# A multi-branch sequence block: attention, gated recurrence, Fourier mixing and feed-forward

A Trainium2 kernel in raw Bass, and a series of changes to it. Each change is traced through the code, then its result is given.

Weights arrive as a stream of `[P, CHUNK]` chunks in the order of `stream_plan`; the sync engine loads them into four `raw` slots, and the scalar and Pool engines split each into a high part in `whi` and a low part in `wlo`. Each `take` call uses the chunk at index `prog.chunk`, and the tensor engine forms products from high and low parts in PSUM banks that the scalar and vector engines empty. Every instruction issued through `Engine.do` increments a counting semaphore and waits on the counts of the events it lists. `loop_of` turns a described body into a hardware loop, where counts become functions of the pass index and `last` gives the newest event marked under a name, which is the previous pass's where this pass has not marked it yet. The branches of a layer are projected from the same hidden state, gated, merged and added into `resid`.

## The inputs

The reference program's inputs, by name, type and shape:

~~~text
x: float32 [1, 512, 1024]
mem: float32 [1, 256, 1024]
g_mix: float32 [1, 1024]
w_in: float32 [1, 1024, 11272]
b_if: float32 [1, 8]
b_gate: float32 [1, 3072]
conv_w: float32 [1, 4, 2048]
conv_b: float32 [1, 2048]
ml_norm_g: float32 [1, 1024]
g_mem: float32 [1, 1024]
w_mem_kv: float32 [1, 1024, 2048]
q_norm_g: float32 [1, 256]
k_norm_g: float32 [1, 256]
w_sb_proj: float32 [1, 1024, 1024]
w_ml_proj: float32 [1, 1024, 1024]
w_x_proj: float32 [1, 1024, 1024]
w_out: float32 [1, 1024, 1024]
g_mlp: float32 [1, 1024]
w_ff1: float32 [1, 1024, 4096]
w_ff2: float32 [1, 4096, 1024]
c_2: float32 [1, 1024]
ctx_2: float32 [1, 256, 1024]
c_ctx_2: float32 [1024]
w_mod_2: float32 [1, 1024, 6144]
b_mod_2: float32 [1, 6144]
norm1_g_2: float32 [1, 1024]
norm2_g_2: float32 [1, 1024]
w_in_2: float32 [1, 1024, 6144]
pool_w_2: float32 [1, 4, 64, 64]
pool_scale_2: float32 [1, 256]
hyena_conv_w_2: float32 [1, 3, 768]
hyena_conv_b_2: float32 [1, 768]
hyena_filt_w1_2: float32 [1, 33, 64]
hyena_filt_b1_2: float32 [1, 64]
hyena_filt_w2_2: float32 [1, 64, 64]
hyena_filt_b2_2: float32 [1, 64]
hyena_filt_w3_2: float32 [1, 64, 1024]
hyena_filt_b3_2: float32 [1, 1024]
hyena_freq_2: float32 [1, 64]
hyena_skip_2: float32 [1, 2, 256]
na_rpb_2: float32 [1, 4, 15, 31]
w_branch_2: float32 [1, 4, 256, 1024]
w_out_2: float32 [1, 1024, 1024]
ffn_w_up_2: float32 [1, 1024, 5632]
ffn_conv_w_2: float32 [1, 3, 2816]
ffn_conv_b_2: float32 [1, 2816]
ffn_w_down_2: float32 [1, 2816, 1024]
final_norm_g_2: float32 [1024]
~~~

## The kernel

This version passes the check below. Parts that the changes do not touch are left out, as marked.

~~~python
from contextlib import ExitStack
import numpy as np
import concourse.bass as bass
from concourse import mybir
F32 = mybir.dt.float32
F32R = mybir.dt.float32r
ALU = mybir.AluOpType
ACT = mybir.ActivationFunctionType
AX = mybir.AxisListType.X
P = 128
D = 1024
KT = D // P
S = 512
TT = S // P
M = 256
MT = M // P
EPS = 1e-6
SB_HEADS, SB_HD = 8, 128
ML_HEADS, ML_HD = 4, 256
X_HEADS, X_HD = 4, 256
FF_TILES = 4 * D // P
MIX = 256
GATES2 = 4
NA_HEADS, NA_HD = 4, 64
GRID = 64
ROWS = S // GRID
FFN = 2816
FFN_TILES = FFN // P
NEG = -1e30
CHUNK = 1024
SLOTS = 4
LEAD = SLOTS - 1
COLS = [("g_mix", 8), ("b_gate", 24), ("conv_w", 64), ("conv_b", 16), ("ml_norm_g", 8), ("g_mem", 8),
# ... lines 34 to 37 left out
COL_AT, NCOLS = {}, 0
# ... lines 39 to 41 left out
CONSTS = ["ident", "ones", "neg_ones", "neg_lower", "keep_before", "hide_not_before", "hide_after",
          "sel0", "sel1", "sel2", "sel3"]
TWO_PI = 6.283185307179586
TWO_PI_PARTS = (6.28125, 0.0019350051879882812, TWO_PI - 6.28125 - 0.0019350051879882812)
ROUND = 1.5 * 2.0 ** 23
PI_BELOW = 3.1415925
class Counter:
    def __init__(self, sem, step=1):
        self.sem, self.step, self.n = sem, step, 0
class Event:
    def __init__(self, counter, k, loop=None, per=None):
        self.counter, self.k, self.loop, self.per = counter, k, loop, per
    def value(self, j, loop, back=0):
        if self.loop is None:
            return self.k
        per = self.loop.per[self.counter] if self.per is None else self.per
        if self.loop is not loop:
            return self.k + per * (self.loop.n - 1)
        if isinstance(j, int):
            return self.k + per * (j - back)
        return j * per + (self.k - per * back)
    def reached(self, loop, back=0):
        per = self.loop.per[self.counter] if self.loop and self.per is None else self.per or 0
        if self.loop is not None and self.loop is not loop:
            return self.k + per * (self.loop.n - 1)
        return self.k - per * back
class Last:
    def __init__(self, event, pending=None, name=None):
        self.event, self.pending, self.name = event, pending, name
class Loop:
    def __init__(self, prog, n, chunks):
        self.prog, self.n, self.chunks = prog, n, chunks
        self.bodies, self.per, self.base, self.marks, self.heads = {}, {}, {}, {}, {}
class Engine:
    def __init__(self, prog, sem):
        self.prog, self.steps, self.counter = prog, [], Counter(sem)
    def do(self, emit, *waits, counter=None):
        counter = counter or self.counter
        loop = self.prog.loop
        event = self.prog.count(counter)
        for w in waits:
            if isinstance(w, Last) and w.pending and w.event is not None:
                loop.heads.setdefault(self, []).append(w.event)
            elif loop and isinstance(w, Event) and w.loop is not loop:
                loop.heads.setdefault(self, []).append(w)
        if loop:
            waits = [w for w in waits if isinstance(w, Last) or w.loop is loop]
        def step(e, j):
            newest = {}
            for w in waits:
                back = 0
                if isinstance(w, Last):
                    if w.pending:
                        if w.name not in w.pending.marks:
                            continue
                        back, w = 1, w.pending.marks[w.name]
                    elif w.event is None:
                        continue
                    else:
                        w = w.event
                value, at = w.value(j, loop, back), w.reached(loop, back)
                if w.counter not in newest or at > newest[w.counter][0]:
                    newest[w.counter] = at, value
            for c, (_, value) in newest.items():
                if not isinstance(value, int) or value > 0:
                    e.wait_ge(c.sem, value)
            emit(e, j).then_inc(counter.sem, counter.step)
        (loop.bodies.setdefault(self, []) if loop else self.steps).append(step)
        return event
    def run(self, e):
        for s in self.steps:
            s(e, 0)
class Program:
    def __init__(self):
        self.loop, self.marks, self.chunk = None, {}, 0
    def count(self, counter):
        loop = self.loop
        if loop is None:
            counter.n += counter.step
            return Event(counter, counter.n)
        loop.base.setdefault(counter, counter.n)
        loop.per[counter] = loop.per.get(counter, 0) + counter.step
        return Event(counter, loop.base[counter] + loop.per[counter], loop)
    def mark(self, name, event):
        (self.loop.marks if self.loop else self.marks)[name] = event
        return event
    def last(self, name):
        if self.loop is None:
            return Last(self.marks.get(name))
        if name in self.loop.marks:
            return Last(self.loop.marks[name])
        return Last(self.marks.get(name), pending=self.loop, name=name)
    def loop_of(self, n, chunks, describe):
        if n == 0:
            return
        loop = self.loop = Loop(self, n, chunks)
        first = self.chunk
        describe()
        assert self.chunk == first + chunks and chunks % SLOTS == 0
        self.chunk = first + chunks * n
        self.loop = None
        for counter, per in loop.per.items():
            counter.n = loop.base[counter] + per * n
        self.marks.update(loop.marks)
        for engine, body in loop.bodies.items():
            def run(e, _, body=body, engine=engine):
                heads = {}
                for w in loop.heads.get(engine, []):
                    heads[w.counter] = max(heads.get(w.counter, 0), w.value(0, None))
                for c, value in heads.items():
                    if value > 0:
                        e.wait_ge(c.sem, value)
                if n == 1:
                    for s in body:
                        s(e, 0)
                else:
                    with e.Fori(0, n) as j:
                        for s in body:
                            s(e, j)
            engine.steps.append(run)
class Machine:
    def __init__(self, nc, total_chunks, stream):
        self.nc, self.prog, self.total, self.stream, self.loaded = nc, Program(), total_chunks, stream, 0
        sem = nc.alloc_semaphore
        self.pe, self.act, self.dve = (Engine(self.prog, sem(n)) for n in ("pe_done", "act_done", "dve_done"))
        self.pool, self.sp = (Engine(self.prog, sem(n)) for n in ("pool_done", "sp_done"))
        self.raw_in = [Counter(sem(f"raw_in{s}"), 16) for s in range(SLOTS)]
        self.hi_split, self.lo_split, self.used = (Counter(sem(n)) for n in ("hi_split", "lo_split", "chunk_used"))
        self.base = -(-nc.sbuf_base // 32) * 32 if isinstance(nc.sbuf_base, int) else 16896
        at = self.place
        self.raw = [at(f"raw{s}", 4 * s, [P, CHUNK]) for s in range(SLOTS)]
        self.whi = [at(f"whi{s}", 16 + 4 * s, [P, CHUNK], F32R) for s in range(SLOTS)]
        self.wlo = [at(f"wlo{s}", 32 + 4 * s, [P, CHUNK], F32R) for s in range(SLOTS)]
        self.bank = [nc.alloc_psum_tensor(f"bank{b}", [P, 512], F32) for b in range(8)]
    def place(self, name, kib, shape, dtype=F32):
        return self.nc.alloc_sbuf_tensor_at(name, shape, dtype, offset=self.base + int(kib * 1024))
    def chunk_event(self, counter, c):
        loop = self.prog.loop
        return Event(counter, c + 1, loop, loop.chunks if loop else 0) if loop else Event(counter, c + 1)
    def split_high(self, c):
        loop, slot = self.prog.loop, c % SLOTS
        raw = Event(self.raw_in[slot], 16 * (c // SLOTS + 1), loop, 16 * loop.chunks // SLOTS if loop else None)
        self.act.do(lambda e, j: e.activation(self.whi[slot][:], self.raw[slot][:], ACT.Copy),
                    raw, self.chunk_event(self.used, c - SLOTS), counter=self.hi_split)
    def take(self, matmuls, *waits):
        c, slot = self.prog.chunk, self.prog.chunk % SLOTS
        self.prog.chunk += 1
        if self.prog.loop or c + LEAD < self.total:
            self.split_high(c + LEAD)
        return self.pe.do(lambda e, j: matmuls(e, j, self.whi[slot], self.wlo[slot]),
                          self.chunk_event(self.lo_split, c), *waits, counter=self.used)
    def start_stream(self):
        for c in range(LEAD):
            self.split_high(c)
        def low_parts(e, _):
            with e.Fori(0, self.total // SLOTS) as j:
                for s in range(SLOTS):
                    e.wait_ge(self.hi_split.sem, j * SLOTS + (s + 1))
                    i = e.tensor_tensor(self.wlo[s][:], self.raw[s][:], self.whi[s][:].bitcast(F32), ALU.subtract)
                    i.then_inc(self.lo_split.sem, 1)
        self.pool.steps.append(low_parts)
    def load_chunks(self, upto):
        first, upto = self.loaded, min(upto, self.total)
        while self.loaded < min(SLOTS, upto) or (self.loaded < upto and self.loaded % SLOTS):
            c, s = self.loaded, self.loaded % SLOTS
            def one(e, _, c=c, s=s):
                if c >= SLOTS:
                    e.wait_ge(self.lo_split.sem, c - SLOTS + 1)
                e.dma_start(self.raw[s][:], self.stream[c]).then_inc(self.raw_in[s].sem, 16)
            self.sp.steps.append(one)
            self.loaded += 1
        rounds = (upto - self.loaded) // SLOTS
        if rounds > 0:
            def many(e, _, first=self.loaded, rounds=rounds):
                with e.Fori(0, rounds) as j:
                    for s in range(SLOTS):
                        e.wait_ge(self.lo_split.sem, j * SLOTS + (first - SLOTS + s + 1))
                        e.dma_start(self.raw[s][:], self.stream[j * SLOTS + (first + s)]).then_inc(self.raw_in[s].sem, 16)
            self.sp.steps.append(many)
            self.loaded += rounds * SLOTS
        while self.loaded < upto:
            c, s = self.loaded, self.loaded % SLOTS
            def one(e, _, c=c, s=s):
                e.wait_ge(self.lo_split.sem, c - SLOTS + 1)
                e.dma_start(self.raw[s][:], self.stream[c]).then_inc(self.raw_in[s].sem, 16)
            self.sp.steps.append(one)
            self.loaded += 1
    def fetch(self, name, dst, src, *waits):
        self.load_chunks(self.prog.chunk + SLOTS)
        return self.sp.do(lambda e, j: e.dma_start(dst, src), *waits, counter=Counter(self.nc.alloc_semaphore(name), 16))
    def bank_free(self, b):
        return self.prog.last(f"bank{b} free")
    def free_bank(self, b, event):
        self.prog.mark(f"bank{b} free", event)
    def product_tile(self, b, hi, lo, *waits, kts=KT, cols=S, at=0, n=None):
        def mm(e, j, whi, wlo):
            out = self.bank[b][:, 0:cols]
            for k in range(kts):
                w = slice(k * P, (k + 1) * P)
                e.matmul(out, whi[:, w], hi[:, k, 0:cols], start=(k == 0), stop=False)
                e.matmul(out, whi[:, w], lo[:, k, 0:cols], start=False, stop=False)
                i = e.matmul(out, wlo[:, w], hi[:, k, 0:cols], start=False, stop=(k == kts - 1))
            return i
        return self.take(mm, self.bank_free(b), *waits)
    def product_rows(self, banks, hi, lo, k0, nk, width, total_k, *waits):
        def mm(e, j, whi, wlo):
            for t, b in enumerate(banks):
# ... lines 249 to 256 left out
        if k0 == 0:
            waits = (*waits, *(self.bank_free(b) for b in banks))
        return self.take(mm, *waits)
    def split(self, hi, lo, src, *waits):
        a = self.act.do(lambda e, j: e.activation(hi(j), src(j), ACT.Copy), *waits)
        return self.dve.do(lambda e, j: e.tensor_tensor(lo(j), src(j), hi(j).bitcast(F32), ALU.subtract), a)
def program(nc, t):
# ... lines 264 to 270 left out
    C = {n: consts[:, i, :] for i, n in enumerate(CONSTS)}
    ident, ones = C["ident"], C["ones"]
    epsc = small[:, 255:256]
    def col(name, i=0):
        return cols[:, COL_AT[name] + i:COL_AT[name] + i + 1]
# ... lines 276 to 308 left out
    def dve_now():
        return Event(dve.counter, dve.counter.n)
    def act_now():
        return Event(act.counter, act.counter.n)
    def pe_now():
        return Event(pe.counter, pe.counter.n)
    def used_now():
        return Event(m.used, m.used.n)
# ... lines 317 to 326 left out
    tm2 = place("sb_tm2", 167, [P, 1280])
    def tiles_to(dst, scale, hi, lo, base=0, cols_=S, count=SLOTS):
        for u in range(count):
            b = prog.chunk % 4
            w = m.product_tile(b, hi, lo, h_ready, cols=cols_)
            ev = act.do(lambda e, j, u=u, b=b: e.activation(dst[:, j * SLOTS + (u + base), 0:cols_], bank[b][:, 0:cols_], ACT.Copy, scale=scale), w)
            m.free_bank(b, ev)
    def rows_to(hi, lo, width, toks, store):
        nk = CHUNK // width
        for k0 in range(0, KT, nk):
            w = m.product_rows(list(range(toks)), hi, lo, k0, nk, width, KT, h_ready)
        for tt in range(toks):
            m.free_bank(tt, store(tt, bank[tt][:, 0:width], w))
# ... lines 340 to 345 left out
    CUT = [0, 512, 896, 1152, 1280]
    kst = place("sb_kst", 172, [P, S])
    vst = place("sb_vst", 174, [P, TT, P])
    def span(c):
        return slice(CUT[c], CUT[c + 1])
    def diag(c):
        return slice(CUT[c], CUT[c] + P)
# ... lines 353 to 370 left out
            def sums(e, j, c=c):
                out = bank[4 + c]
                e.matmul(out[:, 0:P], ident, C["hide_not_before"], start=False, stop=False, skip_group_check=True)
                for jj in range(c, TT):
                    i = e.matmul(out[:, (jj - c) * P:S - P * c], C["neg_lower"] if jj == c else C["neg_ones"], spl[:, span(jj)],
                                 start=False, stop=(jj == TT - 1), skip_group_check=True)
                return i
# ... lines 378 to 408 left out
    def colj(name, i):
        return cols[:, bass.ds(i + COL_AT[name], 1)]
# ... lines 411 to 453 left out
    def out_gate_tiles():
        for u in range(SLOTS):
            b = prog.chunk % 4
            w = m.product_tile(b, hhi, hlo, h_ready)
            m.free_bank(b, act.do(lambda e, j, u=u, b=b: e.activation(mo[:, j * SLOTS + u, :], bank[b][:], ACT.Sigmoid), w, sb_done))
# ... lines 459 to 468 left out
    a = act.do(lambda e, j: e.activation(r_t[:], r_f[:], ACT.Abs), f1, i1)
    a = act.do(lambda e, j: e.activation(r_t[:], r_t[:], ACT.Exp, scale=-1.0), a)
    a = act.do(lambda e, j: e.activation(r_t[:], r_t[:], ACT.Ln, bias=1.0), a)
    x = dve.do(lambda e, j: e.scalar_tensor_tensor(r_f[:], r_f[:], 0.0, r_t[:], ALU.min, ALU.subtract), a)
    x1 = dve.do(lambda e, j: e.memset(r_a[:], 1.0), conv_done)
    x = dve.do(lambda e, j: e.tensor_tensor_scan(r_t[:], r_a[:], r_f[:], 0.0, ALU.mult, ALU.add), x, x1)
    x = dve.do(lambda e, j: e.tensor_tensor(r_i[:], r_i[:], r_t[:], ALU.subtract), x)
    x = dve.do(lambda e, j: e.tensor_tensor_scan(r_f[:], r_a[:], r_i[:], 0.0, ALU.mult, ALU.max), x)
    x = dve.do(lambda e, j: e.tensor_tensor(r_t[:], r_t[:], r_f[:], ALU.add), x)
    acol = small[:, 0:16].rearrange("p (t h) -> p t h", t=TT)
    gcol = small[:, 16:32].rearrange("p (t h) -> p t h", t=TT)
    for tt in range(TT):
        ta = pe.do(lambda e, j, tt=tt: e.transpose(bank[4][:, tt * P:(tt + 1) * P], r_i[:, tt * P:(tt + 1) * P], ident), x, m.bank_free(4))
        tg = pe.do(lambda e, j, tt=tt: e.transpose(bank[5][:, tt * P:(tt + 1) * P], r_t[:, tt * P:(tt + 1) * P], ident), x, m.bank_free(5))
    ac = act.do(lambda e, j: e.activation(acol, bank[4][:].rearrange("p (t c) -> p t c", t=TT)[:, :, 0:ML_HEADS], ACT.Copy), tg)
    m.free_bank(4, ac)
    gc = act.do(lambda e, j: e.activation(gcol, bank[5][:].rearrange("p (t c) -> p t c", t=TT)[:, :, 0:ML_HEADS], ACT.Exp, scale=-1.0), tg)
    m.free_bank(5, gc)
    ml_in = act_now()
    ssq = small[:, 32:48]
    den = small[:, 48:52]
    rden = small[:, 52:56]
    def ml_head():
# ... lines 492 to 496 left out
            def scores(e, j, c=c):
                for k in range(2):
                    i = e.matmul(bank[4 + c][:, 0:S - P * c], kst2[:, k, c * P:(c + 1) * P], mq[:, j * 2 + k, c * P:S],
                                 start=(k == 0), stop=(k == 1))
                return i
# ... lines 502 to 510 left out
                                                          bias=small[:, bass.ds(j + c * 4, 1)]))
        mark("dg read", a)
        m.free_bank(3, a)
        for c in range(TT):
            x = dve.do(lambda e, j, c=c: e.scalar_tensor_tensor(pmat[:, span(c)], bank[4 + c][:, 0:S - P * c], ML_HD ** -0.5, wgt[:, span(c)],
                                                                ALU.mult, ALU.mult), sc, a, last("pmat read"))
        mark("wgt read", x)
        for i in range(TT):
            def sums(e, j, i=i):
                for c in range(i + 1):
                    at = CUT[c] + (i - c) * P
                    ins = e.matmul(bank[4 + i][:, 0:ML_HD + 1], pmat[:, at:at + P], mv[:, c, j, :], start=(c == 0), stop=(c == i))
                return ins
            n = pe.do(sums, x, onescol)
            d = act.do(lambda e, j, i=i: e.activation(den[:, i:i + 1], bank[4 + i][:, ML_HD:ML_HD + 1], ACT.Abs), n, last("den read"))
            d = dve.do(lambda e, j, i=i: e.tensor_scalar(den[:, i:i + 1], den[:, i:i + 1], small[:, bass.ds(j + (16 + i * 4), 1)], None, ALU.max), d, gc)
            d = dve.do(lambda e, j, i=i: e.reciprocal(rden[:, i:i + 1], den[:, i:i + 1]), d, last("rden read"))
            a = act.do(lambda e, j, i=i: e.activation(hm[:, j, i, :], bank[4 + i][:, 0:ML_HD], ACT.Copy, scale=rden[:, i:i + 1]), d, ks)
            m.free_bank(4 + i, a)
            a2 = act.do(lambda e, j, i=i: e.activation(hst[:, i, :], hm[:, j, i, :], ACT.Square, accum_out=small[:, bass.ds(j + (32 + i * 4), 1)]), a, last("hst read"))
        mark("rden read", a)
        mark("den read", d)
        mark("hst read", a2)
        mark("pmat read", n)
    prog.loop_of(ML_HEADS, 0, ml_head)
    a = act.do(lambda e, j: e.activation(ssq, ssq, ACT.Sqrt, bias=epsc, scale=1.0 / ML_HD), act_now())
    rms = dve.do(lambda e, j: e.reciprocal(ssq, ssq), a)
    v_read = pe_now()
    def ml_out():
        for i in range(TT):
            x = dve.do(lambda e, j, i=i: e.tensor_scalar(hst[:, i, :], hm[:, j, i, :], small[:, bass.ds(j + (32 + i * 4), 1)], None, ALU.mult),
                       rms, last("hst turned"))
        for c in range(2):
            def turn(e, j, c=c):
                for i in range(TT):
                    ins = e.transpose(bank[4 + c][:, i * P:(i + 1) * P], hst[:, i, c * P:(c + 1) * P], ident)
                return ins
            tr = pe.do(turn, x, m.bank_free(4 + c))
            y = dve.do(lambda e, j, c=c: e.scalar_tensor_tensor(rows[c][:], bank[4 + c][:], colj("ml_norm_g", j * 2 + c), mo[:, j * 2 + c, :],
                                                                ALU.mult, ALU.mult), tr, v_read, last(f"row{c} read"))
            m.free_bank(4 + c, y)
            mark(f"row{c} read", m.split(lambda j, c=c: mhi[:, j * 2 + c, :], lambda j, c=c: mlo[:, j * 2 + c, :], lambda j, c=c: rows[c][:], y))
        mark("hst turned", tr)
# ... lines 554 to 559 left out
    xv = place("x_v", 136, [P, MT, D])
    xq = place("x_q", 144, [P, KT, S])
    xhi, xlo = place("x_yhi", 144, [P, KT, S], F32R), place("x_ylo", 160, [P, KT, S], F32R)
    xsq = place("x_sq", 176, [P, 2, S])
    xqst = place("x_qst", 180, [P, 2, S])
    xvst = place("x_vst", 184, [P, MT, X_HD])
    xp = place("x_p", 186, [P, TT, M])
    xpt = place("x_pt", 190, [P, MT, S])
# ... lines 568 to 571 left out
    mem_ready = dve_now()
    def mem_tiles(dst, hi, lo, ready, scale=None):
        for u in range(SLOTS):
            b = prog.chunk % 4
            w = m.product_tile(b, hi, lo, ready, cols=M)
            m.free_bank(b, act.do(lambda e, j, u=u, b=b: e.activation(dst[:, j * SLOTS + u, :], bank[b][:, 0:M], ACT.Copy), w, ml_done))
    prog.loop_of(2, SLOTS, lambda: mem_tiles(xk, memhi, memlo, mem_ready))
    def mem_rows():
        for k0 in range(0, KT, 2):
            w = m.product_rows([0, 1], memhi, memlo, k0, 2, 512, KT, mem_ready)
        for tt in range(MT):
            m.free_bank(tt, act.do(lambda e, j, tt=tt: e.activation(xv[:, tt, bass.ds(j * 512, 512)], bank[tt][:], ACT.Copy), w, ml_done))
    prog.loop_of(2, SLOTS, mem_rows)
    prog.loop_of(2, SLOTS, lambda: tiles_to(xq, 1.0, hhi, hlo))
    xq_done = act_now()
    gqk = small[:, 64:66]
    x = dve.do(lambda e, j: e.tensor_tensor(gqk, cols[:, COL_AT["q_norm_g"]:COL_AT["q_norm_g"] + 2],
                                            cols[:, COL_AT["k_norm_g"]:COL_AT["k_norm_g"] + 2], ALU.mult))
    gqk_set = dve.do(lambda e, j: e.tensor_scalar(gqk, gqk, X_HD ** -0.5, None, ALU.mult), x)
    def x_norms():
        a = act.do(lambda e, j: e.activation(xsq[:, :, 0:M], xk[:, bass.ds(j * 2, 2), :], ACT.Square), xq_done, last("xsq read"))
        def over_head(e, j):
            for k in range(2):
                i = e.matmul(bank[4][:, 0:M], ones, xsq[:, k, 0:M], start=(k == 0), stop=(k == 1))
            return i
        s_ = pe.do(over_head, a, m.bank_free(4))
        a = act.do(lambda e, j: e.activation(xr[:, 0:M], bank[4][:, 0:M], ACT.Sqrt, bias=epsc, scale=1.0 / X_HD), s_, last("xr read"))
        m.free_bank(4, a)
        x = dve.do(lambda e, j: e.reciprocal(xr[:, 0:M], xr[:, 0:M]), a)
# ... lines 601 to 605 left out
        def columns(e, j):
            for tt in range(TT):
                for k in range(2):
                    i = e.matmul(bank[5][:, tt:tt + 1], xsq[:, k, tt * P:(tt + 1) * P], ones[:, 0:1], start=(k == 0), stop=(k == 1))
            return i
# ... lines 611 to 620 left out
            def logits(e, j, tt=tt):
                for k in range(2):
                    i = e.matmul(bank[4 + tt][:, 0:M], xqst[:, k, tt * P:(tt + 1) * P], xk[:, j * 2 + k, :], start=(k == 0), stop=(k == 1))
                return i
# ... lines 625 to 638 left out
            def turn(e, j, mt=mt):
                for tt in range(TT):
                    i = e.transpose(bank[4 + mt][:, tt * P:(tt + 1) * P], xp[:, tt, mt * P:(mt + 1) * P], ident)
                return i
# ... lines 643 to 647 left out
            def out(e, j, c=c):
                for mt in range(MT):
                    i = e.matmul(bank[6 + c][:], xvst[:, mt, c * P:(c + 1) * P], xpt[:, mt, :], start=(mt == 0), stop=(mt == MT - 1))
                return i
# ... lines 652 to 658 left out
    mixhi, mixlo = place("mixhi", 104, [P, KT, S], F32R), place("mixlo", 120, [P, KT, S], F32R)
    def split_all(hi, lo, src, n, *waits):
        def body():
            m.split(lambda j: hi[:, j, :], lambda j: lo[:, j, :], lambda j: src[:, j, :], *waits)
        prog.loop_of(n, 0, body)
        return dve_now()
    mix_ready = split_all(mixhi, mixlo, resid, KT, dve_now(), x_done)
    got_x = m.fetch("in_x_again", resid[:], t["xT"], mix_ready)
    def add_tiles(hi, lo, ready, *waits):
        for u in range(SLOTS):
            b = prog.chunk % 4
            w = m.product_tile(b, hi, lo, ready)
            m.free_bank(b, dve.do(lambda e, j, u=u, b=b: e.tensor_tensor(resid[:, j * SLOTS + u, :], bank[b][:], resid[:, j * SLOTS + u, :], ALU.add),
                                  w, *waits))
    prog.loop_of(2, SLOTS, lambda: add_tiles(mixhi, mixlo, mix_ready, got_x))
    out_done = used_now()
# ... lines 675 to 677 left out
    HALF = FF_TILES // 2
# ... lines 679 to 681 left out
    def up_tiles(ready, free):
        for u in range(SLOTS):
            b, p = prog.chunk % 4, u % 2
            w = m.product_tile(b, hhi, hlo, ready)
            a = act.do(lambda e, j, b=b, p=p: e.activation(fr[p][:], bank[b][:], ACT.Relu), w, last(f"fr{p} read"))
            m.free_bank(b, a)
            x = dve.do(lambda e, j, p=p: e.tensor_tensor(ft[p][:], fr[p][:], fr[p][:], ALU.mult), a, last(f"ft{p} read"))
            mark(f"fr{p} read", x)
            mark(f"ft{p} read", m.split(lambda j, u=u: uhi[:, j * SLOTS + u, :], lambda j, u=u: ulo[:, j * SLOTS + u, :], lambda j, p=p: ft[p][:], x, free))
    def down(hi, lo, nk, ready, finish):
        for n in range(nk // 2):
            def mm(e, j, whi, wlo, n=n):
                for o in range(4):
                    for kk in range(2):
                        k, w = 2 * n + kk, slice((kk * 4 + o) * P, (kk * 4 + o + 1) * P)
                        e.matmul(bank[o][:], whi[:, w], hi[:, k, :], start=(k == 0), stop=False)
                        e.matmul(bank[o][:], whi[:, w], lo[:, k, :], start=False, stop=False)
                        i = e.matmul(bank[o][:], wlo[:, w], hi[:, k, :], start=False, stop=(k == nk - 1))
                return i
# ... lines 701 to 720 left out
    def mod_tiles():
        for u in range(SLOTS):
            b = prog.chunk % 4
            def mm(e, j, whi, wlo, b=b):
                for k in range(KT):
                    w = slice(k * P, (k + 1) * P)
                    e.matmul(bank[b][:, 0:4], whi[:, w], crhs[:, k, :], start=(k == 0), stop=False, skip_group_check=True)
                    i = e.matmul(bank[b][:, 0:2], wlo[:, w], crhs[:, k, 0:2], start=False, stop=(k == KT - 1), skip_group_check=True)
                return i
            w = m.take(mm, m.bank_free(b), c_ready)
            m.free_bank(b, dve.do(lambda e, j, u=u, b=b: e.tensor_reduce(mod[:, j * SLOTS + u, :], bank[b][:, 0:4].rearrange("p (s w) -> p w s", s=2), AX, ALU.add), w))
# ... lines 732 to 749 left out
    kr, ks_ = place("hy_kr", 138, [P, TT, 512]), place("hy_ks", 146, [P, TT, 512])
    kt_ = place("hy_kt", 196, [P, 512])
    got = [m.fetch(f"in_f{i}", dst, t[src], ff_done) for i, (dst, src) in enumerate(
        ((feats[:], "feats"), (fw1[:], "filt_w1"), (fw2[:], "filt_w2"), (fw3[:], "filt_w3"), (window[:], "window")))]
    one_row = dve.do(lambda e, j: e.memset(fh2[64:65, :], 1.0), ff_done)
    def sine(dst, ps, bias, *waits):
        f = cols[0:64, COL_AT["freq"]:COL_AT["freq"] + 1]
        x = dve.do(lambda e, j: e.tensor_scalar(fa[:], ps, bias, f, ALU.add, ALU.mult), *waits)
        x = dve.do(lambda e, j: e.tensor_scalar(fb[:], fa[:], 1.0 / TWO_PI, ROUND, ALU.mult, ALU.add), x)
        x = dve.do(lambda e, j: e.tensor_scalar(fb[:], fb[:], -ROUND, None, ALU.add), x)
        for part in TWO_PI_PARTS:
            x = dve.do(lambda e, j, part=part: e.scalar_tensor_tensor(fa[:], fb[:], -part, fa[:], ALU.mult, ALU.add), x)
        x = dve.do(lambda e, j: e.tensor_scalar(fa[:], fa[:], PI_BELOW, -PI_BELOW, ALU.min, ALU.max), x)
        return act.do(lambda e, j: e.activation(dst, fa[:], ACT.Sin), x)
    p1 = pe.do(lambda e, j: e.matmul(bank[4][0:64, :], fw1[:], feats[:], start=True, stop=True), got[0], got[1], m.bank_free(4))
# ... lines 765 to 785 left out
    for o in range(2):
        a = act.do(lambda e, j, o=o: e.activation(fnorm[:, o * MIX:(o + 1) * MIX], bank[6 + o][:, 0:MIX], ACT.Copy), n)
        x = dve.do(lambda e, j, o=o: e.scalar_tensor_tensor(fnorm[:, o * MIX:(o + 1) * MIX], bank[6 + o][:, MIX:2 * MIX], EPS,
                                                            fnorm[:, o * MIX:(o + 1) * MIX], ALU.add, ALU.add), a)
        m.free_bank(6 + o, x)
    inv = dve.do(lambda e, j: e.reciprocal(fnorm[:], fnorm[:]), x)
    hf = filt[:].rearrange("p t (o d c) -> p t o d c", o=2, d=2)
    z0 = None
    for o in range(2):
        z0 = dve.do(lambda e, j, o=o: e.memset(filt[0:1, 0, o * 512 + MIX:(o + 1) * 512], 0.0), n, filt_made)
    for tt in range(TT):
        for o in range(2):
            cs = slice(o * MIX, (o + 1) * MIX)
            fo, ba = slice(o * 512, o * 512 + MIX), slice(o * 512 + MIX, (o + 1) * 512)
            x = dve.do(lambda e, j, tt=tt, cs=cs, fo=fo, ba=ba: e.tensor_tensor(psum_[:, tt, cs], filt[:, tt, fo], filt[:, tt, ba], ALU.add), z0)
            x = dve.do(lambda e, j, tt=tt, cs=cs, fo=fo, ba=ba: e.tensor_tensor(pdif[:, tt, cs], filt[:, tt, fo], filt[:, tt, ba], ALU.subtract), z0)
    m.split(lambda j: fsh[:], lambda j: fsl[:], lambda j: psum_[:], x)
    sd = m.split(lambda j: fdh[:], lambda j: fdl[:], lambda j: pdif[:], x)
    def spectrum(dst, hi, lo):
        for n in range(2):
            def mm(e, j, whi, wlo, n=n):
                for f in range(2):
                    for k in range(TT):
                        w = slice((f * TT + k) * P, (f * TT + k + 1) * P)
                        e.matmul(bank[2 * n + f][:], whi[:, w], hi[:, k, :], start=(k == 0), stop=False)
                        e.matmul(bank[2 * n + f][:], whi[:, w], lo[:, k, :], start=False, stop=False)
                        i = e.matmul(bank[2 * n + f][:], wlo[:, w], hi[:, k, :], start=False, stop=(k == TT - 1))
                return i
            w = m.take(mm, sd, *[m.bank_free(2 * n + f) for f in range(2)])
            for f in range(2):
                m.free_bank(2 * n + f, dve.do(lambda e, j, n=n, f=f: e.tensor_tensor(dst[:, 2 * n + f, :], bank[2 * n + f][:], kt_[:], ALU.mult), w, kn_set))
    kn_set = act.do(lambda e, j: e.activation(kt_[:], fnorm[:], ACT.Copy, scale=1.0 / S), inv)
    spectrum(kr, fsh, fsl)
    spectrum(ks_, fdh, fdl)
    spectra = dve_now()
    ctx = place("ctx", 104, [P, KT, M])
    chi, clo = place("ctxhi", 112, [P, KT, M], F32R), place("ctxlo", 120, [P, KT, M], F32R)
    kctx = place("kctx", 198.25, [P, 2, M])
    vctx = place("vctx", 200.25, [P, MT, MIX])
    sqc = [place(f"sqc{i}", 128 + i, [P, M]) for i in range(2)]
    got_ctx = m.fetch("in_ctx", ctx[:], t["ctxT"], spectra, used_now())
    spec_done = used_now()
    norm(ctx, M, chi, clo, lambda k: gsc[:, 8 + k:9 + k], lambda k: mod[:, SH1 + k, 1:2], sqc, place("rc", 130, [P, M]), got_ctx, mod_ready)
    ctx_ready = dve_now()
    for i in range(2):
        b = prog.chunk % 4
        w = m.product_tile(b, chi, clo, ctx_ready, cols=M)
        m.free_bank(b, act.do(lambda e, j, i=i, b=b: e.activation(kctx[:, i, :], bank[b][:, 0:M], ACT.Copy), w))
    for k0 in (0, 4):
        w = m.product_rows([0, 1], chi, clo, k0, 4, MIX, KT, ctx_ready)
    for tt in range(MT):
        m.free_bank(tt, act.do(lambda e, j, tt=tt: e.activation(vctx[:, tt, :], bank[tt][:, 0:MIX], ACT.Copy), w))
    ctx_done = used_now()
    sqd = [place(f"sqd{i}", 104 + 2 * i, [P, S]) for i in range(2)]
# ... lines 840 to 843 left out
    POOL, FNET, HY, NQ, NK = 0, 2, 4, 10, 12
    h_written = act_now()
    for i in range(14):
        b = prog.chunk % 4
        w = m.product_tile(b, hhi, hlo, h_ready)
        m.free_bank(b, act.do(lambda e, j, i=i, b=b: e.activation(pj[:, i, :], bank[b][:], ACT.Copy), w))
    for k0 in (0, 4):
        w = m.product_rows([0, 1, 2, 3], hhi, hlo, k0, 4, MIX, KT, h_ready)
    for tt in range(TT):
        m.free_bank(tt, act.do(lambda e, j, tt=tt: e.activation(nv[:, tt, :], bank[tt][:, 0:MIX], ACT.Copy), w))
    pj_done = act_now()
    yhi2, ylo2 = place("y2hi", 164, [P, 8, S], F32R), place("y2lo", 180, [P, 8, S], F32R)
    LEFT = 8
# ... lines 857 to 869 left out
        def twice(dst, a_, w, x):
            return dve.do(lambda e, j: e.tensor_tensor(dst[:, 2 * w - 1:pn], a_[:, 2 * w - 1:pn], a_[:, w - 1:pn - w], ALU.add), x)
# ... lines 872 to 902 left out
                def mm(e, j, whi, wlo, s=s, n=n, parts=parts):
                    for i in range(2):
                        for kk in range(2):
                            w = slice(kk * 512, (kk + 1) * 512)
                            vhi, vlo = parts(2 * n + kk, i)
                            e.matmul(bank[i][:], vhi, whi[:, w], start=(s == 0 and n == 0 and kk == 0), stop=False)
                            e.matmul(bank[i][:], vlo, whi[:, w], start=False, stop=False)
                            ins = e.matmul(bank[i][:], vhi, wlo[:, w], start=False, stop=(s == 1 and n == 1 and kk == 1))
                    return ins
                w = m.take(mm, ready, *([m.bank_free(0), m.bank_free(1)] if s == n == 0 else []))
        return w
    def fourier_part(s):
        def part(k, i):
            w = slice(i * 256 + s * P, i * 256 + (s + 1) * P)
            return vh[:, k, w], vl[:, k, w]
        return part
# ... lines 919 to 938 left out
            def turn(e, j, i=i):
                for tt in range(TT):
                    ins = e.transpose(bank[4 + i][:, tt * P:(tt + 1) * P], pj[:, HY + i, tt * P:(tt + 1) * P], ident)
                return ins
# ... lines 943 to 969 left out
        def part(hi, lo):
            return lambda k, i: (hi[:, k, i * P:(i + 1) * P], lo[:, k, i * P:(i + 1) * P])
# ... lines 972 to 980 left out
    NE = 2 * ROWS - 2
# ... lines 982 to 1012 left out
                def turn(e, j, b=b, k0=k0, nk=nk):
                    for k in range(nk):
                        ins = e.transpose(bank[b][:, k * P:(k + 1) * P], pr[:, (k0 + k) * P:(k0 + k + 1) * P], ident)
                    return ins
# ... lines 1017 to 1023 left out
        def out(e, j, h=h, ph=ph):
            for k in range(TT + MT):
                lhs = nv[:, k, h * NA_HD:(h + 1) * NA_HD] if k < TT else vctx[:, k - TT, h * NA_HD:(h + 1) * NA_HD]
                ins = e.matmul(bank[3][ph, :], lhs, prt[:, k, :], start=(k == 0), stop=(k == TT + MT - 1))
            return ins
# ... lines 1029 to 1043 left out
            def mm(e, j, whi, wlo):
                for b in range(GATES2):
                    for k in range(2):
                        wt = slice((2 * b + k) * P, (2 * b + k + 1) * P)
                        e.matmul(bank[4 + b][:], whi[:, wt], yhi2[:, 2 * b + k, :], start=(k == 0), stop=False)
                        e.matmul(bank[4 + b][:], whi[:, wt], ylo2[:, 2 * b + k, :], start=False, stop=False)
                        ins = e.matmul(bank[4 + b][:], wlo[:, wt], yhi2[:, 2 * b + k, :], start=False, stop=(k == 1))
                return ins
# ... lines 1052 to 1062 left out
    mg_ready = dve_now()
    def gated_add(gate, store_at=None):
        return lambda b, at, w: dve.do(lambda e, j: e.scalar_tensor_tensor(resid[:, at(j), :], bank[b][:], mod[:, bass.ds(at(j) + gate, 1), 0:1].rearrange("p a b -> p (a b)"),
                                                                          resid[:, at(j), :], ALU.mult, ALU.add), w)
    def out_tiles():
        for u in range(SLOTS):
            b = prog.chunk % 4
            w = m.product_tile(b, mghi, mglo, mg_ready)
            m.free_bank(b, gated_add(G1)(b, lambda j, u=u: j * SLOTS + u, w))
# ... lines 1072 to 1083 left out
    def ffn_up():
        for p in range(2):
            b = prog.chunk % 4
            w = m.product_tile(b, hhi, hlo, h_ready)
            a = act.do(lambda e, j, b=b, p=p: e.activation(gpad[p][:, 1:S + 1], bank[b][:], ACT.Copy), w, gz, last(f"gpad{p} read"))
            m.free_bank(b, a)
            x = dve.do(lambda e, j, p=p: e.tensor_scalar(gacc[p][:], gpad[p][:, 0:S], colj("ffn_conv_w", j * 2 + p), colj("ffn_conv_b", j * 2 + p), ALU.mult, ALU.add),
# ... lines 1091 to 1116 left out
    with nc.Block() as block:
# ... lines 1118 to 1122 left out
        def _(e):
            sp.run(e)
            e.wait_ge(last_out.counter.sem, 16)
def stream_plan():
    plan = []
    full = list(range(KT))
    def tiles(w, first, n, ks=full):
        for i in range(n):
            plan.append((w, ks, first + i * P, P))
    def rows(w, first, width, n, k_tiles=KT):
        nk = CHUNK // width
        for i in range(n):
            for k0 in range(0, k_tiles, nk):
                plan.append((w, list(range(k0, k0 + nk)), first + i * width, width))
    def gated(gate_first, proj):
        for i in range(KT):
            tiles("w_in", gate_first + i * P, 1)
            tiles(proj, i * P, 1)
    sbq, sbk, sbv, mq, mk, mv, mo = (i * D for i in range(7))
    mi = 7 * D
    xq = mi + 2 * ML_HEADS
    gate = xq + D
    tiles("w_in", sbq, 8)
    tiles("w_in", sbk, 8)
    rows("w_in", sbv, 512, 2)
    gated(gate, "w_sb_proj")
    tiles("w_in", mq, 8)
    tiles("w_in", mk, 8)
    rows("w_in", mv, 512, 2)
    tiles("w_in", mo, 8)
    tiles("w_i", 0, 1)
    tiles("w_f", 0, 1)
    gated(gate + D, "w_ml_proj")
    tiles("w_mem_kv", 0, 8)
    rows("w_mem_kv", D, 512, 2)
    tiles("w_in", xq, 8)
    gated(gate + 2 * D, "w_x_proj")
    tiles("w_out", 0, 8)
    for half in range(2):
        tiles("w_ff1", half * 2 * D, 16)
        for g in range(2):
            for n in range(FF_TILES // 4):
                k = half * (FF_TILES // 2) + 2 * n
                plan.append(("w_ff2", [k, k + 1], g * 512, 512))
    tiles("w_mod", 0, 48)
    for mat in ("cos0", "sin0"):
        for n in range(2):
            plan.append((mat, "pairs", 2 * n, P))
    k_at = MIX * 6
    tiles("w_in_2", k_at, 2)
    rows("w_in_2", k_at + MIX, MIX, 1)
    tiles("w_in_2", 0, 14)
    rows("w_in_2", k_at + MIX, MIX, 1)
    for mat in ("fcos", "fsin"):
        rows(mat, 0, 512, 1, TT)
    for order in range(2):
        for mat in ("cos1", "sin1"):
            for n in range(2):
                plan.append((mat, "pairs", 2 * n, P))
        for mat in ("cos1", "sin1"):
            rows(mat, 0, 512, 1, TT)
    for i in range(KT):
        for b in range(GATES2):
            tiles("w_in_2", 8 * MIX + b * D + i * P, 1)
        plan.append(("w_branch", full, i * P, P))
    tiles("w_out_2", 0, 8)
    for i in range(FFN_TILES):
        tiles("w_up", FFN + i * P, 1)
        tiles("w_up", i * P, 1)
    for g in range(2):
        for n in range(FFN_TILES // 2):
            plan.append(("w_down", [2 * n, 2 * n + 1], g * 512, 512))
    return plan
def shape_constants():
# ... lines 1197 to 1225 left out
    out["na_hide"] = np.tile(np.where(ok, 0.0, NEG), (2, 2 * ROWS - 2)).astype(f)
    return out
def kernel(**inputs):
    from concourse import bacc
    from concourse.bass_utils import run_bass_kernel_spmd
    f = np.float32
    a = {k: np.asarray(v) for k, v in inputs.items()}
    const = shape_constants()
    def columns(v, n):
        return v.reshape(n, P).T
    def padded(v):
        out = np.zeros((P, 1), f)
        out[:v.size, 0] = v.reshape(-1)
        return out
# ... lines 1240 to 1268 left out
    def turned(x, n):
        return np.ascontiguousarray(x.reshape(n, KT, P).transpose(2, 1, 0))
# ... lines 1271 to 1284 left out
    t = {n: nc.dram_tensor(f"in_{n}_dram", v.shape, mybir.dt.from_np(v.dtype), kind="ExternalInput").ap() for n, v in arrays.items()}
    t["out"] = nc.dram_tensor("out_dram", (P, KT, S), F32, kind="ExternalOutput").ap()
# ... lines 1287 to 1291 left out
~~~

## The check

Each version is built for the chip and then run in the instruction-level simulator with its race detector on. The run must end, and the outputs must be finite and agree with the reference within bounds. A version can fail by a data race (a PSUM bank conflict among them), a semaphore race, a deadlock, NaN or inf, wrong values, a read of memory that it has not written, or a refusal by the build. The simulator fills memory that was never written with NaN and refuses most reads of bytes that still belong to an earlier tile.

## Change 1, to the kernel above

~~~diff
--- before.py
+++ after.py
@@ -529,7 +529,6 @@
             m.free_bank(4 + i, a)
             a2 = act.do(lambda e, j, i=i: e.activation(hst[:, i, :], hm[:, j, i, :], ACT.Square, accum_out=small[:, bass.ds(j + (32 + i * 4), 1)]), a, last("hst read"))
         mark("rden read", a)
-        mark("den read", d)
         mark("hst read", a2)
         mark("pmat read", n)
     prog.loop_of(ML_HEADS, 0, ml_head)
@@ -814,7 +813,7 @@
             w = m.take(mm, sd, *[m.bank_free(2 * n + f) for f in range(2)])
             for f in range(2):
                 m.free_bank(2 * n + f, dve.do(lambda e, j, n=n, f=f: e.tensor_tensor(dst[:, 2 * n + f, :], bank[2 * n + f][:], kt_[:], ALU.mult), w, kn_set))
-    kn_set = act.do(lambda e, j: e.activation(kt_[:], fnorm[:], ACT.Copy, scale=1.0 / S), inv)
+    kn_set = act.do(lambda e, j: e.activation(kt_[:], fnorm[:], ACT.Copy), inv)
     spectrum(kr, fsh, fsl)
     spectrum(ks_, fdh, fdl)
     spectra = dve_now()
~~~

The change removes the `den read` mark at the end of `ml_head` and drops `scale=1.0 / S` from the copy of `fnorm` into `kt_`. Two things are to be checked: whether each head's `Abs` write of `den` comes after the previous head's vector-engine reads of it, and whether the path through `kt_`, `kr` and `ks_` to the inverse transform applies the factor 1/S exactly once.

With the line gone, the name `den read` is missing from the loop's marks, and the step skips it at `if w.name not in w.pending.marks:`. On the scalar engine, for each of the four `i`, the activation that writes `hm[:, j, i, :]` waits on `d`, the reciprocal of `den[:, i:i + 1]`, which itself waits on the `tensor_scalar`. The next head's `Abs` stands behind all four of those waits in the scalar engine's own program, so both vector reads have finished before it issues. The first place holds.

`inv` is the reciprocal of `fnorm`, and `kn_set` now copies it into `kt_` unscaled. `spectrum` multiplies each bank by `kt_` into `kr` and `ks_`, so both hold values 512 times those they held with `scale=1.0 / S`. The diff puts no 1/512 elsewhere, and the inverse transform is linear in its input. The inverse transform of each of the two orders therefore gives 512 times what it should for its input, while the `resid` to which `gated_add(G1)` adds the merged branches carries no such factor. The output is wrong.

Verdict: it gives wrong values.

Result: the version gave wrong values.

~~~text
output 0 (1, 512, 1024): relative error 1.414e+00 (under 2e-2 is asked for); farthest at (0, 344, 850): 213.99302673339844 for -119.53437042236328
~~~

## Change 2, to the kernel above

~~~diff
--- before.py
+++ after.py
@@ -814,7 +814,7 @@
             w = m.take(mm, sd, *[m.bank_free(2 * n + f) for f in range(2)])
             for f in range(2):
                 m.free_bank(2 * n + f, dve.do(lambda e, j, n=n, f=f: e.tensor_tensor(dst[:, 2 * n + f, :], bank[2 * n + f][:], kt_[:], ALU.mult), w, kn_set))
-    kn_set = act.do(lambda e, j: e.activation(kt_[:], fnorm[:], ACT.Copy, scale=1.0 / S), inv)
+    kn_set = act.do(lambda e, j: e.activation(kt_[:], fnorm[:], ACT.Copy), inv)
     spectrum(kr, fsh, fsl)
     spectrum(ks_, fdh, fdl)
     spectra = dve_now()
~~~

The change drops `scale=1.0 / S` from the activation that copies `fnorm` into `kt_`, leaving a plain copy. Two things are to be checked: whether the factor 1/S is applied exactly once between `fnorm` and the result of the `cos1` and `sin1` products, and whether `kn_set` still orders the write of `kt_` before the multiplications in `spectrum` that read it.

`inv` is the reciprocal of `fnorm`, and an activation computes its function of scale times input plus bias, so the old line stored `inv` divided by S, which is 512. The new line stores `inv` itself. In `spectrum` each of the four banks is multiplied by `kt_` into `dst`, once for `kr` and once for `ks_`, so every element of both is 512 times larger. The diff adds no 1/512 elsewhere, and the `cos1` and `sin1` products are linear in what they multiply. The factor that was applied once is now applied zero times.

`kn_set` is still the event returned by `act.do`, and all eight multiplications list `w, kn_set`. `spectrum` runs outside any loop, so each waits for a fixed count of `act_done`, raised by the activation's own `then_inc`. The order holds, and no multiplication reads `kt_` early.

The arithmetic decides. The filtered signal enters one of the four branches in `yhi2`, and the merged product is added to a `resid` that carries no such factor, so the output leaves its bound.

Verdict: it gives wrong values.

Result: the version gave wrong values.

~~~text
output 0 (1, 512, 1024): relative error 1.414e+00 (under 2e-2 is asked for); farthest at (0, 344, 850): 213.99302673339844 for -119.5342788696289
~~~

## Change 3, to the kernel above

~~~diff
--- before.py
+++ after.py
@@ -145,12 +145,8 @@
         self.marks.update(loop.marks)
         for engine, body in loop.bodies.items():
             def run(e, _, body=body, engine=engine):
-                heads = {}
                 for w in loop.heads.get(engine, []):
-                    heads[w.counter] = max(heads.get(w.counter, 0), w.value(0, None))
-                for c, value in heads.items():
-                    if value > 0:
-                        e.wait_ge(c.sem, value)
+                    e.wait_ge(w.counter.sem, w.value(0, None))
                 if n == 1:
                     for s in body:
                         s(e, 0)
~~~

The change makes `loop_of` emit one wait per event in `loop.heads`, in recorded order, instead of one wait per semaphore on the largest positive count. Two things are to be checked: whether every recorded event, including any whose count is zero or less, gives a wait that can be built and satisfied, and whether the sequence of waits on each semaphore holds the engine until the largest count.

Events reach `loop.heads` from `prog.count`, whose count is at least one step, or from helpers such as `dve_now()`, whose count is `counter.n` and starts at 0. A `chunk_event` made inside a loop carries that loop, so `w.loop is not loop` keeps its counts out of the list. `w.value(0, None)` turns each recorded event into a fixed integer. A wait for 0 is an ordinary `wait_ge` that is true at once, and a positive count belongs to work described before the loop.

In the `add_tiles` loop the vector engine records `got_x` four times, each 16 on a semaphore that one DMA raises by 16. Four waits for 16 now stand where one stood, and all pass once that DMA lands. Where counts differ, as between the free events of banks 0 and 1 that `mem_rows` records from the `mem_tiles` loop, both on `act_done`, the waits run in sequence and the count never falls. A smaller wait after a larger one passes at once, and a larger one after a smaller one still holds. The loop starts only when the largest count of each semaphore is reached.

Verdict: it passes the check.

Result: the version passed the check.

## Change 4, to the kernel above

~~~diff
--- before.py
+++ after.py
@@ -1145,18 +1145,26 @@
     tiles("w_in", sbq, 8)
     tiles("w_in", sbk, 8)
     rows("w_in", sbv, 512, 2)
-    gated(gate, "w_sb_proj")
+    for h in range(SB_HEADS):
+        tiles("w_in", gate + h * P, 1)
+        tiles("w_mod", 2 * h * P, 1)
+        tiles("w_in", mo + h * P, 1)
+        tiles("w_mod", (2 * h + 1) * P, 1)
+    tiles("w_sb_proj", 0, 8)
+    tiles("w_i", 0, 1)
+    tiles("w_f", 0, 1)
     tiles("w_in", mq, 8)
     tiles("w_in", mk, 8)
     rows("w_in", mv, 512, 2)
-    tiles("w_in", mo, 8)
-    tiles("w_i", 0, 1)
-    tiles("w_f", 0, 1)
+    tiles("w_mod", 16 * P, 16)
     gated(gate + D, "w_ml_proj")
     tiles("w_mem_kv", 0, 8)
     rows("w_mem_kv", D, 512, 2)
-    tiles("w_in", xq, 8)
-    gated(gate + 2 * D, "w_x_proj")
+    for h in range(X_HEADS):
+        tiles("w_in", xq + h * X_HD, 2)
+        tiles("w_in", gate + 2 * D + h * X_HD, 2)
+    tiles("w_mod", 32 * P, 16)
+    tiles("w_x_proj", 0, 8)
     tiles("w_out", 0, 8)
     for half in range(2):
         tiles("w_ff1", half * 2 * D, 16)
@@ -1164,7 +1172,6 @@
             for n in range(FF_TILES // 4):
                 k = half * (FF_TILES // 2) + 2 * n
                 plan.append(("w_ff2", [k, k + 1], g * 512, 512))
-    tiles("w_mod", 0, 48)
     for mat in ("cos0", "sin0"):
         for n in range(2):
             plan.append((mat, "pairs", 2 * n, P))
~~~

The change reorders the entries of `stream_plan`, interleaving gate, `w_mod`, `mo` and `xq` tiles and moving `w_sb_proj`, `w_x_proj`, `w_i` and `w_f`, while `program` is untouched. Two things are to be checked: whether each chunk holds the weights that the `take` call at its index multiplies by, and whether the plan's length still equals the number of chunks that `program` takes.

`take` picks a chunk by `prog.chunk` alone, and the sync engine loads `self.stream[c]` for that index, so the plan's order must match the program's. Both plans begin with 8 + 8 + 8 chunks, and chunk 24 is the first gate tile in each. At chunk 25 the program expects the first tile of `w_sb_proj`, since `gated` placed it there; the new plan has the first tile of `w_mod`. Chunks 64 to 71 were the eight `mo` tiles that `out_gate_tiles` multiplies; they are now `w_i`, `w_f` and six `mq` tiles. `mod_tiles`, at 202 to 249, starts on `w_ff2`.

The moved entries numbered 16 + 8 + 2 + 8 + 16 + 48 = 98. The new ones number 32 + 8 + 2 + 16 + 16 + 16 + 8 = 98. The length is unchanged, and from chunk 250, the first `cos0` entry, the plans agree.

Every chunk has the same shape and every wait is met, so the program runs to its end. The products of chunks 25 to 249 use foreign weights, which makes the output finite but wrong.

Verdict: it gives wrong values.

Result: the version gave wrong values.

~~~text
output 0 (1, 512, 1024): relative error 1.414e+00 (under 2e-2 is asked for); farthest at (0, 375, 365): 63.97560501098633 for -225.817626953125
~~~
